# A change to a kernel

A Trainium2 kernel in Tile for eight cores. Each change is traced through the code before it is run; then its result is given, and at the end why.

## The inputs

From the reference program:

~~~python
D_MODEL = 2048
BATCH = 1
SEQ = 256
DEPTH = 2
N_A_LAYERS = DEPTH // 2
N_B_LAYERS = DEPTH - N_A_LAYERS
MLA_HEADS = 16
Q_LORA = 512
KV_LORA = 512
QK_NOPE = 128
QK_ROPE = 64
QK_HEAD = QK_NOPE + QK_ROPE
V_HEAD = 128
MLA_WIDTH = MLA_HEADS * V_HEAD
A_IN_COLS = Q_LORA + KV_LORA + QK_ROPE + MLA_WIDTH
ROPE_THETA = 10000.0
Q_BLOCK = 128
DIL_GROUPS = ((128, 1), (512, 4), (2048, 16))
N_GROUPS = 3
DIL_HEADS = 16
DIL_HEAD_DIM = 128
DIL_WIDTH = DIL_HEADS * DIL_HEAD_DIM
B_Q_COLS = N_GROUPS * DIL_WIDTH
B_IN_COLS = B_Q_COLS + DIL_WIDTH
KV_SHARED_COLS = 2 * N_GROUPS * DIL_WIDTH
LOOKBACK = 128
BAND_BLK = 128
ALIBI_MAX = 8.0
EPS = 1e-6
NEG_INF = -1e30
kernel_name = "yoco_mla_dilated_alibi_hybrid"
_drawn_inputs = setup_float32
def setup_float32(seed: int = 0) -> dict:
    key = jax.random.key(0)
    ks = jax.random.split(key, 20)
    f32 = jnp.float32
    def w(k, shape, fan_in):
        return jax.random.normal(k, shape, f32) * (fan_in ** -0.5)
    def gain(k, shape):
        return 1.0 + 0.02 * jax.random.normal(k, shape, f32)
    nA, nB = N_A_LAYERS, N_B_LAYERS
    return {
        "x": jax.random.normal(ks[0], (BATCH, SEQ, D_MODEL), f32),
        "a_ln": gain(ks[1], (nA, D_MODEL)),
        "a_w_in": w(ks[2], (nA, D_MODEL, A_IN_COLS), D_MODEL),
        "a_ln_q": gain(ks[3], (nA, Q_LORA)),
        "a_w_q_up": w(ks[4], (nA, Q_LORA, MLA_HEADS * QK_HEAD), Q_LORA),
        "a_ln_kv": gain(ks[5], (nA, KV_LORA)),
        "a_w_kv_up": w(ks[6], (nA, KV_LORA, MLA_HEADS * (QK_NOPE + V_HEAD)), KV_LORA),
        "a_q_norm": gain(ks[7], (nA, QK_HEAD)),
        "a_k_norm": gain(ks[8], (nA, QK_HEAD)),
        "a_w_o": w(ks[9], (nA, MLA_WIDTH, D_MODEL), MLA_WIDTH),
        "kv_ln": gain(ks[10], (D_MODEL,)),
        "kv_w": w(ks[11], (D_MODEL, KV_SHARED_COLS), D_MODEL),
        "kv_k_norm": gain(ks[12], (N_GROUPS, DIL_HEAD_DIM)),
        "b_ln": gain(ks[13], (nB, D_MODEL)),
        "b_w_in": w(ks[14], (nB, D_MODEL, B_IN_COLS), D_MODEL),
        "b_q_norm": gain(ks[15], (nB, N_GROUPS, DIL_HEAD_DIM)),
        "b_w_o": w(ks[16], (nB, DIL_WIDTH, D_MODEL), DIL_WIDTH),
    }
def setup_float32(seed=0):
    import zlib
    import numpy as np
    out = dict(_drawn_inputs(seed))
    spreads = {}
    factors = {'a_ln': 8.0,
     'a_ln_q': 8.0,
     'a_ln_kv': 8.0,
     'a_q_norm': 8.0,
     'a_k_norm': 8.0,
     'kv_ln': 8.0,
     'kv_k_norm': 8.0,
     'b_ln': 8.0,
     'b_q_norm': 8.0}
    for name, (base, spread) in spreads.items():
        noise = np.random.default_rng([zlib.crc32(name.encode()), seed]).standard_normal(out[name].shape)
        drawn = base * np.exp(spread * noise) if base else spread * noise
        out[name] = __import__('jax').numpy.asarray(drawn.astype(out[name].dtype))
    for name, factor in factors.items():
        out[name] = (out[name] * factor).astype(out[name].dtype)
    return out
def setup_inputs():
    return {k: jnp.asarray(v).astype(jnp.bfloat16) for k, v in setup_float32(0).items()}
~~~

## The kernel

This version passes the check below.

~~~python
import math
import ml_dtypes
import numpy as np
import concourse.bass as bass
from concourse import mybir
F32 = mybir.dt.float32
F16 = mybir.dt.float16
BF = mybir.dt.bfloat16
ACT = mybir.ActivationFunctionType
ALU = mybir.AluOpType
AX = mybir.AxisListType.X
GROUPS = [list(range(8))]
EPS = 1e-6
NB = 2
KT = 16
DILS = (1, 4, 16)
NEG = -1e30
DEPTH = 4
def input_shard_spec():
    return {}
def _tables():
    p = np.arange(128)
    ident = np.eye(128, dtype=np.float32)
    half = 32
    inv = (10000.0 ** (-np.arange(half, dtype=np.float32) / half)).astype(np.float32)
    rope = []
    for b in range(NB):
        ang = (p + 128 * b).astype(np.float32)[:, None] * inv[None, :]
        c, s = np.cos(ang), np.sin(ang)
        rope += [c, c, -s, s]
    rope = np.concatenate(rope, 1).astype(np.float32)
    i = (128 + p)[:, None]
    j = np.arange(256)[None, :]
    rel = i - j
    mask_a = np.where(rel >= 0, 0.0, NEG).astype(np.float32)
    slopes = 2.0 ** (-8.0 * np.arange(1, 17, dtype=np.float32) / 16.0)
    valid = [(rel >= 0) & (rel % d == 0) & (rel // d <= 128) for d in DILS]
    bias = np.empty((8, 128, 2, 3, 256), np.float32)
    for c in range(8):
        for h in range(2):
            for g in range(3):
                bias[c, :, h, g, :] = np.where(valid[g], -slopes[2 * c + h] * rel, NEG)
    cst = np.concatenate([ident, rope, mask_a], 1).astype(np.float32)
    return ident.astype(ml_dtypes.bfloat16), cst, bias.reshape(8 * 128, 1536)
def kernel(tc, ins, outs):
    nc = tc.nc
    out = outs[0]
    V, S, T = nc.vector, nc.scalar, nc.tensor
    idb_np, cst_np, bias_np = _tables()
    idb_d = nc.inline_tensor(idb_np, name="c_identb")
    cst_d = nc.inline_tensor(cst_np, name="c_consts")
    bias_d = nc.inline_tensor(bias_np, name="c_bias")
    from contextlib import ExitStack
    with ExitStack() as es:
        wp = es.enter_context(tc.sbuf_pool(name="weights", bufs=1))
        ap = es.enter_context(tc.sbuf_pool(name="acts", bufs=1))
        sp = es.enter_context(tc.sbuf_pool(name="small", bufs=2))
        pt = es.enter_context(tc.psum_pool(name="ps_t", bufs=2))
        pm = es.enter_context(tc.psum_pool(name="ps_m", bufs=3))
        psc = es.enter_context(tc.psum_pool(name="ps_s", bufs=1))
        po = es.enter_context(tc.psum_pool(name="ps_o", bufs=1))
        pid = nc.sync.partition_id()
        pidp = nc.gpsimd.partition_id()
        es.enter_context(tc.manual_schedule(engines={mybir.EngineType.PE}))
        def A(shape, dt, name):
            return ap.tile(shape, dt, name=name)
        def W(shape, name, tag=None):
            return wp.tile(shape, BF, name=name, tag=tag or name)
        def tiny(n, name, dt=F32):
            return sp.tile([128, n], dt, name=name, tag=name)
        payc = [A([128, 258], BF, f"payc{b}") for b in range(NB)]
        evc = [A([128, 8, 258], BF, f"evc{b}") for b in range(NB)]
        payo = [A([128, 2, 128], F16, f"payo{b}") for b in range(NB)]
        evo = [A([128, 8, 256], F16, f"evo{b}") for b in range(NB)]
        payh = [A([128, 2, 128], F16, f"payh{b}") for b in range(NB)]
        evh = [A([128, 8, 256], F16, f"evh{b}") for b in range(NB)]
        pays = [A([128, 1], F32, f"pays{b}") for b in range(NB)]
        evs = [A([128, 8, 1], F32, f"evs{b}") for b in range(NB)]
        payg = [A([128, 2, 128], F16, f"payg{b}") for b in range(NB)]
        evg = [evc[b][:, :, 0:256].bitcast(F16) for b in range(NB)]
        payf = [A([128, 256], BF, f"payf{b}") for b in range(NB)]
        evf = [evo[b][:].bitcast(BF) for b in range(NB)]
        S.preload_act_table_set("natural_log_exp_and_others")
        shared = [t[:] for grp in (evc, evo, evh, evs) for t in grp]
        cc = es.enter_context(tc.collective(replica_groups=GROUPS, shared_outs=shared, sems=12))
        sem_it = iter(cc.sems)
        def gather(ev, pay):
            sem = next(sem_it)
            inc = cc.remote_dma_broadcast_einops(ev, pay, remote_sem=sem, repeat="R p f -> S p R f")
            cc.wait_inc(sem, inc, acquire=[ev])
        x_d = ins["x"][0]
        idb = A([128, 128], BF, "idb")
        nc.scalar.dma_start(out=idb[:], in_=idb_d[:, :])
        xt = ap.tile([128, NB, 2048], BF, name="xt", tag="xt")
        w_in = ins["a_w_in"][0].rearrange("(k p) c -> p k c", p=128)
        w_a = W([128, 4096], "w_a", "w_a")
        wc = w_a[:, 0:2048].rearrange("p (k c) -> p k c", k=KT)
        wkv = w_a[:, 2048:4096].rearrange("p (k c) -> p k c", k=4)
        def ldx(b, h):
            nc.sync.dma_start(out=xt[:, b, 1024 * h:1024 * h + 1024], in_=x_d[b * 128:(b + 1) * 128, 1024 * h:1024 * h + 1024])
        ldx(0, 0)
        ldx(0, 1)
        vec = A([62, 128], BF, "vec")
        row = 0
        for nm, n in (("a_ln", 16), ("kv_ln", 16), ("b_ln", 16), ("a_ln_q", 4), ("a_ln_kv", 4),
                      ("kv_k_norm", 3), ("b_q_norm", 3)):
            v_d = ins[nm]
            src = v_d[:, :] if nm == "kv_k_norm" else (v_d[0] if len(v_d.shape) > 1 else v_d[:])
            if len(src.shape) == 1:
                src = src.rearrange("(k p) -> k p", p=128)
            nc.scalar.dma_start(out=vec[row:row + n, :], in_=src)
            row += n
        for h in range(2):
            ks = slice(8 * h, 8 * h + 8)
            nc.sync.dma_start(out=wc[:, ks, :], in_=w_in[:, ks, bass.ds(pid * 128, 128)])
        cst = A([128, 640], F32, "cst")
        nc.scalar.dma_start(out=cst[:], in_=cst_d[:, :])
        gB = A([128, 2, 192], BF, "gB")
        nc.scalar.dma_start(out=gB[:, 0, :], in_=ins["a_q_norm"][0:1, :].to_broadcast([128, 192]))
        nc.scalar.dma_start(out=gB[:, 1, :], in_=ins["a_k_norm"][0:1, :].to_broadcast([128, 192]))
        ldx(1, 0)
        ldx(1, 1)
        chain = []
        def ld(dst, src):
            i = nc.sync.dma_start(out=dst, in_=src)
            if len(chain) >= DEPTH:
                tc.add_manual_dep(i.ins, chain[-DEPTH].ins.name,
                                  mybir.DependencyInfo(mybir.DependencyClass.Sync, mybir.DependencyReason.DATA))
            chain.append(i)
        wg = W([128, KT, 320], "wg", "wg")
        wkv_d = ins["a_w_kv_up"][0].rearrange("(k p) c -> p k c", p=128)
        wq_d = ins["a_w_q_up"][0].rearrange("(k p) c -> p k c", p=128)
        for h in range(4):
            ks = slice(4 * h, 4 * h + 4)
            ld(wg[:, ks, 0:64], w_in[:, ks, 1024:1088])
            ld(wg[:, ks, 64:320], w_in[:, ks, bass.ds(pid * 256 + 1088, 256)])
        for h in range(2):
            ks = slice(2 * h, 2 * h + 2)
            ld(wkv[:, ks], wkv_d[:, ks, bass.ds(pid * 512, 512)])
        wq = W([128, 4, 384], "wq")
        for h in range(2):
            ks = slice(2 * h, 2 * h + 2)
            ld(wq[:, ks], wq_d[:, ks, bass.ds(pid * 384, 384)])
        xs = A([128, NB, 256], BF, "xs")
        ld(xs[:], x_d.rearrange("(b p) c -> p b c", p=128)[:, :, bass.ds(pid * 256, 256)])
        kv_d = ins["kv_w"].rearrange("(k p) (t c) -> p k t c", p=128, t=6)
        bin_d = ins["b_w_in"][0].rearrange("(k p) (t c) -> p k t c", p=128, t=4)
        sl = bass.ds(pid * 256, 256)
        def load_b(dst, src):
            for q in range(4):
                ks = slice(4 * q, 4 * q + 4)
                ld(dst[:, ks], src[:, ks])
        wo = W([128, KT, 256], "wo", "wo")
        load_b(wo[:], ins["a_w_o"][0].rearrange("(k p) c -> p k c", p=128)[:, :, sl])
        wk = W([128, KT, 3, 256], "wk")
        wqb = W([128, KT, 3, 256], "wqb")
        for g in range(3):
            load_b(wk[:, :, g, :], kv_d[:, :, g, sl])
        for g in range(3):
            load_b(wqb[:, :, g, :], bin_d[:, :, g, sl])
        id32 = cst[:, 0:128]
        id16 = A([128, 128], F16, "id16")
        V.tensor_copy(id16[:], idb[:])
        id16q = A([128, 128], F16, "id16q")
        V.tensor_scalar(out=id16q[:], in0=idb[:], scalar1=0.25, scalar2=None, op0=ALU.mult)
        ones = A([128, 1], BF, "ones")
        V.memset(ones[:], 1.0)
        rope_c = [cst[:, 128 + 128 * b:128 + 128 * b + 64] for b in range(NB)]
        rope_s = [cst[:, 192 + 128 * b:192 + 128 * b + 64] for b in range(NB)]
        mask_a = cst[:, 384:640]
        gT = A([128, 62], F32, "gT")
        lnc = A([128, 1], F32, "lnc")
        def rsqrt(dst, src, bias=0.0):
            t = sp.tile([128, 8], F32, name="lnt", tag="lnt")
            n = src.shape[-1]
            S.activation(t[:, 0:n], src, ACT.Ln, bias=bias)
            S.activation(dst, t[:, 0:n], ACT.Exp, scale=-0.5)
        def silu_pre(gps, r, tag):
            nr = tiny(1, "nr")
            V.tensor_scalar(out=nr[:], in0=r, scalar1=-1.0, scalar2=None, op0=ALU.mult)
            e = sp.tile([128, 256], F32, name="sil_e", tag="sil_e")
            S.activation(e[:], gps, ACT.Exp, scale=nr[:])
            V.tensor_scalar(out=e[:], in0=e[:], scalar1=1.0, scalar2=1e18, op0=ALU.add, op1=ALU.min)
            S.activation(e[:], e[:], ACT.Ln)
            S.activation(e[:], e[:], ACT.Exp, scale=-1.0)
            sg = sp.tile([128, 256], F16, name="sil_g", tag="sil_g")
            V.scalar_tensor_tensor(out=sg[:], in0=gps, scalar=r, in1=e[:], op0=ALU.mult, op1=ALU.mult)
            return sg
        def silu_T(sg, dst):
            ps = pt.tile([128, 2, 128], F16, name="sil_p", tag="tp")
            for j in range(2):
                T.transpose(ps[:, j, :], sg[:, 128 * j:128 * j + 128], id16[:])
            S.copy(dst, ps[:])
        xh = ap.tile([128, KT, 256], F16, name="xh", tag="xh")
        xl = ap.tile([128, KT, 256], F16, name="xl", tag="xl")
        sgA = A([128, NB, 2, 128], F16, "sgA")
        krope = A([128, NB, 64], F32, "krope")
        khi = A([128, 3, 256], BF, "khi")
        klo = A([128, 3, 256], BF, "klo")
        vA = A([128, NB, 2, 128], F16, "vA")
        xsT = A([128, 2, 256], F32, "xsT")
        e1s, rxs, ixs, spes, rxq = [], [], [], [], []
        for b in range(NB):
            e1s.append(A([128, 1], F32, f"e1_{b}"))
            rxs.append(A([128, 1], F32, f"rx_{b}"))
            ixs.append(A([128, 1], F32, f"ix_{b}"))
            rxq.append(A([128, 1], F32, f"rxq_{b}"))
            spes.append(A([128, 1], F32, f"spe_{b}"))
        def ropef(dst, src, b, nh):
            c = rope_c[b].unsqueeze(1).to_broadcast([128, nh, 64])
            s0 = rope_s[b][:, 0:32].unsqueeze(1).to_broadcast([128, nh, 32])
            s1 = rope_s[b][:, 32:64].unsqueeze(1).to_broadcast([128, nh, 32])
            t1 = sp.tile([128, 2, 64], F32, name="rp1", tag="rp1")
            t2 = sp.tile([128, 2, 64], F32, name="rp2", tag="rp2")
            V.tensor_tensor(out=t1[:, 0:nh, :], in0=src, in1=c, op=ALU.mult)
            V.tensor_tensor(out=t2[:, 0:nh, 0:32], in0=src[:, :, 32:64], in1=s0, op=ALU.mult)
            V.tensor_tensor(out=t2[:, 0:nh, 32:64], in0=src[:, :, 0:32], in1=s1, op=ALU.mult)
            V.tensor_tensor(out=dst, in0=t1[:, 0:nh, :], in1=t2[:, 0:nh, :], op=ALU.add)
        def a_stage1(b, first=False):
            tk = slice(128 * b, 128 * b + 128)
            cps = pm.tile([128, 128], F32, name="cps", tag="mm")
            def tr(q):
                ps = pt.tile([128, 4, 128], BF, name="xps", tag="tp")
                for i in range(4):
                    k = 4 * q + i
                    T.transpose(ps[:, i, :], xt[:, b, 128 * k:128 * k + 128], idb[:])
                if first and q == 0:
                    pv = po.tile([128, 62], BF, name="pv", tag="o")
                    T.transpose(pv[:], vec[:], idb[0:62, 0:62])
                    V.tensor_copy(gT[:], pv[:])
                    nc.gpsimd.tensor_copy(lnc[:], gT[:, bass.ds(pidp + 48, 1)])
                for i in range(4):
                    k = 4 * q + i
                    S.activation(xh[:, k, tk], ps[:, i, :], ACT.Copy, scale=gT[:, k:k + 1])
                    V.scalar_tensor_tensor(out=xl[:, k, tk], in0=ps[:, i, :], scalar=gT[:, k:k + 1],
                                           in1=xh[:, k, tk], op0=ALU.mult, op1=ALU.subtract)
            def cm(q):
                for k in range(4 * q, 4 * q + 4):
                    T.matmul(cps[:], wc[:, k, :], xh[:, k, tk], start=(k == 0), stop=False)
                    T.matmul(cps[:], wc[:, k, :], xl[:, k, tk], start=False, stop=(k == KT - 1))
            tr(0)
            tr(1)
            cm(0)
            tr(2)
            cm(1)
            tr(3)
            cm(2)
            cm(3)
            sq = sp.tile([128, 128], BF, name="csq", tag="csq")
            S.activation(sq[:], cps[:], ACT.Square)
            V.tensor_scalar(out=payc[b][:, 0:128], in0=cps[:], scalar1=lnc[:], scalar2=None, op0=ALU.mult)
            V.scalar_tensor_tensor(out=payc[b][:, 128:256], in0=cps[:], scalar=lnc[:], in1=payc[b][:, 0:128],
                                   op0=ALU.mult, op1=ALU.subtract)
            ssp = po.tile([128, 1], F32, name="ssp", tag="o")
            T.matmul(ssp[:], sq[:], ones[:], start=True, stop=True)
            V.tensor_copy(payc[b][:, 256:257], ssp[:])
            V.tensor_tensor(out=payc[b][:, 257:258], in0=ssp[:], in1=payc[b][:, 256:257], op=ALU.subtract)
            gather(evc[b][:], payc[b][:])
        def x_stats(b):
            junk = sp.tile([128, 2048], BF, name="xsq", tag="xsq", bufs=1)
            ssx = tiny(1, "ssx")
            S.activation(junk[:], xt[:, b, :], ACT.Square, accum_out=ssx[:])
            V.tensor_scalar(out=ixs[b][:], in0=ssx[:], scalar1=1.0 / 2048, scalar2=EPS, op0=ALU.mult, op1=ALU.add)
            V.tensor_scalar(out=e1s[b][:], in0=ixs[b][:], scalar1=EPS, scalar2=None, op0=ALU.mult)
            rsqrt(rxs[b][:], ixs[b][:])
            V.tensor_scalar(out=rxq[b][:], in0=rxs[b][:], scalar1=192 ** -0.5, scalar2=None, op0=ALU.mult)
        gst = {}
        def a_gate(b):
            tk = slice(128 * b, 128 * b + 128)
            gps = pm.tile([128, 320], F32, name="gps", tag="mm")
            for k in range(KT):
                T.matmul(gps[:], xh[:, k, tk], wg[:, k, :], start=(k == 0), stop=False, skip_group_check=True)
                T.matmul(gps[:, 0:64], xl[:, k, tk], wg[:, k, 0:64], start=False, stop=(k == KT - 1), skip_group_check=True)
            junk2 = sp.tile([128, 64], BF, name="pesq", tag="pesq")
            S.activation(junk2[:], gps[:, 0:64], ACT.Square, scale=rxq[b][:], accum_out=spes[b][:])
            kg = sp.tile([128, 1, 64], F32, name="kg", tag="kg")
            V.scalar_tensor_tensor(out=kg[:, 0, :], in0=gps[:, 0:64], scalar=rxs[b][:], in1=gB[:, 1, 128:192], op0=ALU.mult, op1=ALU.mult)
            ropef(krope[:, b:b + 1, :], kg[:], b, 1)
            gst[b] = silu_pre(gps[:, 64:320], rxs[b][:], f"A{b}")
        def a_gate_T(b):
            tk = slice(128 * b, 128 * b + 128)
            silu_T(gst[b], sgA[:, b])
            ps = pt.tile([128, 2, 128], BF, name="xsp", tag="tp")
            for j in range(2):
                T.transpose(ps[:, j, :], xs[:, b, 128 * j:128 * j + 128], idb[:])
            V.tensor_scalar(out=xsT[:, :, tk], in0=ps[:], scalar1=1.0 / 16, scalar2=None, op0=ALU.mult)
        def softmax(scores, n):
            s = sp.tile([128, 768], F32, name="sbuf_s", tag="sbuf_s")
            (ps, scale, bia) = scores
            m = tiny(1, "mx")
            if len(ps.shape) == 3:
                dst = s[:, 0:n].rearrange("p (g k) -> p g k", g=ps.shape[1])
            else:
                dst = s[:, 0:n]
            if scale is None:
                V.tensor_tensor(out=dst, in0=ps, in1=bia, op=ALU.add)
            else:
                V.scalar_tensor_tensor(out=dst, in0=ps, scalar=scale, in1=bia, op0=ALU.mult, op1=ALU.add)
            V.tensor_reduce(out=m[:], in_=s[:, 0:n], axis=AX, op=ALU.max, negate=True)
            den = tiny(1, "den")
            P = sp.tile([128, 768], F16, name="P", tag="P")
            S.activation(P[:, 0:n], s[:, 0:n], ACT.Exp, bias=m[:], accum_out=den[:])
            dg = sp.tile([128, 128], F16, name="dg", tag="dg")
            V.reciprocal(den[:], den[:])
            V.tensor_scalar(out=dg[:], in0=id16[:], scalar1=den[:], scalar2=None, op0=ALU.mult)
            return P, dg
        def p_transpose(P, dg, n):
            PT = sp.tile([128, 768], F16, name="PT", tag="PT")
            nt = n // 128
            step = 3 if nt == 6 else 4
            for s0 in range(0, nt, step):
                s1 = min(nt, s0 + step)
                pp = pt.tile([128, 512], F32, name="ptp", tag="tp")
                for s in range(s0, s1):
                    T.matmul(pp[:, 128 * (s - s0):128 * (s - s0) + 128], P[:, 128 * s:128 * s + 128], dg[:],
                             start=True, stop=True)
                if s0 == 0:
                    V.tensor_copy(PT[:, 128 * s0:128 * s1], pp[:, 0:128 * (s1 - s0)])
                else:
                    S.copy(PT[:, 128 * s0:128 * s1], pp[:, 0:128 * (s1 - s0)])
            return PT
        def pv_mul(PT, n, vtile, sg, dst):
            nt = n // 128
            o = po.tile([128, 128], F32, name="ops", tag="o")
            for s in range(nt):
                T.matmul(o[:], vtile(s), PT[:, 128 * s:128 * s + 128], start=(s == 0), stop=(s == nt - 1))
            V.scalar_tensor_tensor(out=dst, in0=o[:], scalar=1.0 / 64, in1=sg, op0=ALU.mult, op1=ALU.mult)
        def a_stage2(b):
            nk = 128 * (b + 1)
            qps = pm.tile([128, 2, 192], F32, name="qps", tag="mm")
            kvps = pm.tile([128, 2, 256], F32, name="kvps", tag="mm")
            for i in range(4):
                for hl in range(2):
                    T.matmul(kvps[:], evc[b][:, 4 + i, 128 * hl:128 * hl + 128], wkv[:, i, :],
                             start=(i == 0 and hl == 0), stop=(i == 3 and hl == 1))
            for i in range(4):
                for hl in range(2):
                    T.matmul(qps[:], evc[b][:, i, 128 * hl:128 * hl + 128], wq[:, i, :],
                             start=(i == 0 and hl == 0), stop=(i == 3 and hl == 1))
            red = tiny(2, "red")
            V.tensor_reduce(out=red[:], in_=evc[b][:, :, 256:258].rearrange("p (t r) o -> p t r o", t=2),
                            axis=mybir.AxisListType.XY, op=ALU.add)
            it = tiny(2, "it")
            V.tensor_scalar(out=it[:], in0=red[:], scalar1=1.0 / 512, scalar2=e1s[b][:], op0=ALU.mult, op1=ALU.add)
            tq = tiny(1, "tq")
            V.tensor_scalar(out=tq[:], in0=it[:, 0:1], scalar1=192 * EPS, scalar2=None, op0=ALU.mult)
            w = tiny(1, "w")
            V.tensor_scalar(out=w[:], in0=spes[b][:], scalar1=EPS, scalar2=it[:, 1:2], op0=ALU.add, op1=ALU.mult)
            rkv = tiny(1, "rkv")
            rsqrt(rkv[:], it[:, 1:2])
            sst = tiny(4, "sst")
            jq = sp.tile([128, 192], BF, name="jq", tag="jq")
            R = tiny(8, "R")
            for j in range(2):
                S.activation(jq[:, 0:128], kvps[:, j, 0:128], ACT.Square, scale=192 ** -0.5, accum_out=sst[:, 2 + j:3 + j])
            rsqrt(R[:, 2:4], sst[:, 2:4], w[:])
            kn = sp.tile([128, 2, 128], F32, name="kn", tag="kn", bufs=1)
            kpe = sp.tile([128, 2, 64], F32, name="kpe", tag="kpe", bufs=1)
            for j in range(2):
                V.scalar_tensor_tensor(out=kn[:, j, :], in0=kvps[:, j, 0:128], scalar=R[:, 2 + j:3 + j],
                                       in1=gB[:, 1, 0:128], op0=ALU.mult, op1=ALU.mult)
            V.tensor_scalar(out=R[:, 4:6], in0=R[:, 2:4], scalar1=it[:, 1:2], scalar2=rkv[:], op0=ALU.mult, op1=ALU.mult)
            for j in range(2):
                V.tensor_scalar(out=kpe[:, j, :], in0=krope[:, b, :], scalar1=R[:, 4 + j:5 + j], scalar2=None, op0=ALU.mult)
            qhi = sp.tile([128, 3, 128], BF, name="qhi", tag="qhi", bufs=1)
            qlo = sp.tile([128, 3, 128], BF, name="qlo", tag="qlo", bufs=1)
            tk = slice(128 * b, 128 * b + 128)
            def tsplit(n0, n1, pe, hi, lo):
                ps = pt.tile([128, 3, 128], F32, name="qkp", tag="tp")
                T.transpose(ps[:, 0, :], n0, id32)
                T.transpose(ps[:, 1, :], n1, id32)
                T.transpose(ps[:, 2, :], pe[:].rearrange("p a b -> p (a b)"), id32)
                S.copy(hi, ps[:])
                V.tensor_tensor(out=lo, in0=ps[:], in1=hi, op=ALU.subtract)
            tsplit(kn[:, 0, :], kn[:, 1, :], kpe, khi[:, :, tk], klo[:, :, tk])
            qg = sp.tile([128, 2, 192], F32, name="qg", tag="qg", bufs=1)
            V.tensor_tensor(out=qg[:], in0=qps[:], in1=gB[:, 0, :].unsqueeze(1).to_broadcast([128, 2, 192]), op=ALU.mult)
            qpe = sp.tile([128, 2, 64], F32, name="qpe", tag="qpe", bufs=1)
            ropef(qpe[:], qg[:, :, 128:192], b, 2)
            tsplit(qg[:, 0, 0:128], qg[:, 1, 0:128], qpe, qhi[:], qlo[:])
            for j in range(2):
                S.activation(jq[:], qps[:, j, :], ACT.Square, accum_out=sst[:, j:j + 1])
            rsqrt(R[:, 0:2], sst[:, 0:2], tq[:])
            S.activation(vA[:, b], kvps[:, :, 128:256], ACT.Copy, scale=rkv[:])
            res = []
            for j in range(2):
                sc = psc.tile([128, 256], F32, name="scA", tag="sc")
                pairs = ((qhi, khi), (qhi, klo), (qlo, khi))
                for n, (qa, ka) in enumerate(pairs):
                    T.matmul(sc[:, 0:nk], qa[:, j, :], ka[:, j, 0:nk], start=(n == 0), stop=False)
                for n, (qa, ka) in enumerate(pairs):
                    ps_ = slice(64 * j, 64 * j + 64)
                    T.matmul(sc[:, 0:nk], qa[ps_, 2, :], ka[ps_, 2, 0:nk], start=False, stop=(n == 2))
                res.append(softmax((sc[:, 0:nk], R[:, j:j + 1], mask_a[:, 256 - nk:256]), nk))
            gst["att", b] = res
        def a_stage2b(b):
            nk = 128 * (b + 1)
            res = gst["att", b]
            PTs = [p_transpose(P, dg, nk) for P, dg in res]
            for j in range(2):
                pv_mul(PTs[j], nk, lambda q, j=j: vA[:, q, j, :], sgA[:, b, j, :], payo[b][:, j, :])
            gather(evo[b][:], payo[b][:].rearrange("p a b -> p (a b)"))
        def a_stage3(b):
            tk = slice(128 * b, 128 * b + 128)
            hp = pm.tile([128, 2, 128], F32, name="hp", tag="mm")
            for cb in range(2):
                for k in range(KT):
                    T.matmul(hp[:, cb, :], wo[:, k, 128 * cb:128 * cb + 128], evo[b][:, k // 2, 128 * (k % 2):128 * (k % 2) + 128],
                             start=(k == 0), stop=(k == KT - 1))
            V.scalar_tensor_tensor(out=payh[b][:], in0=hp[:], scalar=4.0, in1=xsT[:, :, tk], op0=ALU.mult, op1=ALU.add)
            gather(evh[b][:], payh[b][:].rearrange("p a b -> p (a b)"))
            sq = sp.tile([128, 2, 128], BF, name="hsq", tag="hsq")
            S.activation(sq[:], payh[b][:], ACT.Square)
            ssp = po.tile([128, 1], F32, name="hss", tag="o")
            for cb in range(2):
                T.matmul(ssp[:], sq[:, cb, :], ones[:], start=(cb == 0), stop=(cb == 1))
            V.tensor_copy(pays[b][:], ssp[:])
            gather(evs[b][:], pays[b][:])
        kTb = A([128, 6, 256], F16, "kTb")
        vB = A([128, NB, 3, 2, 128], F16, "vB")
        sgB = A([128, NB, 2, 128], F16, "sgB")
        class BBlock:
            def __init__(self, b):
                self.b = b
                self.tk = slice(128 * b, 128 * b + 128)
                self.nk = 128 * (b + 1)
                self.hk, self.hb = hk_all[:, b], hb_all[:, b]
                for k in range(KT):
                    src = evh[b][:, k // 2, 128 * (k % 2):128 * (k % 2) + 128]
                    V.tensor_scalar(out=self.hk[:, k, :], in0=src, scalar1=gT[:, 16 + k:17 + k], scalar2=None, op0=ALU.mult)
                    S.activation(self.hb[:, k, :], src, ACT.Copy, scale=gT[:, 32 + k:33 + k])
                mh = tiny(1, "mh")
                V.tensor_reduce(out=mh[:], in_=evs[b][:].rearrange("p r o -> p (r o)"), axis=AX, op=ALU.add)
                V.tensor_scalar(out=mh[:], in0=mh[:], scalar1=1.0 / 2048, scalar2=EPS / 256, op0=ALU.mult, op1=ALU.add)
                self.r16 = tiny(1, "r16")
                rsqrt(self.r16[:], mh[:])
                self.e2 = tiny(1, "e2")
                V.tensor_scalar(out=self.e2[:], in0=mh[:], scalar1=EPS, scalar2=None, op0=ALU.mult)
                self.e2k = tiny(1, "e2k")
                V.tensor_scalar(out=self.e2k[:], in0=mh[:], scalar1=128 * EPS, scalar2=None, op0=ALU.mult)
                self.qTb = sp.tile([128, 6, 128], F16, name="qTb", tag="qTb")
            def chunk(self, parts):
                ps = pm.tile([128, 512], F32, name="bps", tag="mm")
                c0 = 0
                for lhs, rhs in parts:
                    w = rhs(0).free_size()
                    for k in range(KT):
                        T.matmul(ps[:, c0:c0 + w], lhs[:, k, :], rhs(k), start=(k == 0), stop=(k == KT - 1))
                    c0 += w
                return ps
            def norm(self, ps, items):
                n = len(items)
                ss = tiny(4, "bss")
                jb = sp.tile([128, 128], BF, name="jb", tag="jb")
                for i, (isq, t) in enumerate(items):
                    S.activation(jb[:], ps[:, 128 * i:128 * i + 128], ACT.Square, scale=128 ** -0.5 if isq else 1.0,
                                 accum_out=ss[:, i:i + 1])
                nkk = sum(1 for q, _ in items if not q)
                rr = tiny(4, "brr")
                if nkk:
                    rsqrt(rr[:, 0:nkk], ss[:, 0:nkk], self.e2k[:])
                if nkk < n:
                    rsqrt(rr[:, nkk:n], ss[:, nkk:n], self.e2[:])
                nrm = sp.tile([128, 512], F16, name="nrm", tag="nrm")
                for i in range(n):
                    V.tensor_scalar(out=nrm[:, 128 * i:128 * i + 128], in0=ps[:, 128 * i:128 * i + 128],
                                    scalar1=rr[:, i:i + 1], scalar2=None, op0=ALU.mult)
                return nrm
            def norm_T(self, nrm, items):
                n = len(items)
                tp = pt.tile([128, 4, 128], F16, name="btp", tag="tp")
                for i in range(n):
                    T.transpose(tp[:, i, :], nrm[:, 128 * i:128 * i + 128], id16[:])
                for i in range(0, n, 2):
                    isq, t = items[i]
                    dst = self.qTb[:, t:t + 2, :] if isq else kTb[:, t:t + 2, self.tk]
                    gcol = (59 if isq else 56) + t // 2
                    S.activation(dst, tp[:, i:i + 2, :], ACT.Copy, scale=gT[:, gcol:gcol + 1])
            IT = ([(False, 0), (False, 1), (False, 2), (False, 3)],
                  [(False, 4), (False, 5), (True, 0), (True, 1)],
                  [(True, 2), (True, 3), (True, 4), (True, 5)])
            def c0(self):
                self.n0 = self.norm(self.chunk([(self.hk, lambda k: wk[:, k, 0:2, :])]), self.IT[0])
            def t0(self):
                self.norm_T(self.n0, self.IT[0])
            def c1(self):
                self.n1 = self.norm(self.chunk([(self.hk, lambda k: wk[:, k, 2, :]), (self.hb, lambda k: wqb[:, k, 0, :])]), self.IT[1])
            def t1(self):
                self.norm_T(self.n1, self.IT[1])
            def c2(self):
                self.n2 = self.norm(self.chunk([(self.hb, lambda k: wqb[:, k, 1:3, :])]), self.IT[2])
            def t2(self):
                self.norm_T(self.n2, self.IT[2])
            def c3(self):
                b = self.b
                p3 = self.chunk([(self.hb, lambda k: wgb[:, k, :]), (self.hk, lambda k: wv0[:, k, :])])
                self.sg = silu_pre(p3[:, 0:256], self.r16[:], f"B{b}")
                V.tensor_scalar(out=vB[:, b, 0], in0=p3[:, 256:512].rearrange("p (j d) -> p j d", j=2), scalar1=self.r16[:],
                                scalar2=None, op0=ALU.mult)
            def t3(self):
                silu_T(self.sg, sgB[:, self.b])
            def c4(self):
                b = self.b
                p4 = self.chunk([(self.hk, lambda k: wv12[:, k, :, :])])
                V.tensor_scalar(out=vB[:, b, 1], in0=p4[:, 0:256].rearrange("p (j d) -> p j d", j=2), scalar1=self.r16[:],
                                scalar2=None, op0=ALU.mult)
                S.activation(vB[:, b, 2], p4[:, 256:512].rearrange("p (j d) -> p j d", j=2), ACT.Copy, scale=self.r16[:])
            def scores(self, j):
                nk = self.nk
                sc = psc.tile([128, 1024], F32, name="scB", tag="sc")
                for g in range(3):
                    T.matmul(sc[:, nk * g:nk * g + nk], self.qTb[:, 2 * g + j, :], kTb[:, 2 * g + j, 0:nk], start=True, stop=True)
                return softmax((sc[:, 0:3 * nk].rearrange("p (g k) -> p g k", g=3), None, bias[:, j, :, 256 - nk:256]), 3 * nk)
            def ptr(self, pd):
                return p_transpose(pd[0], pd[1], 3 * self.nk)
            def pvm(self, PT, j):
                b, nt = self.b, self.b + 1
                pv_mul(PT, 3 * self.nk, lambda q: vB[:, q % nt, q // nt, j, :], sgB[:, b, j, :], payg[b][:, j, :])
            def send(self):
                gather(evg[self.b], payg[self.b][:].rearrange("p a b -> p (a b)"))
            def proj(self):
                b = self.b
                yp = pm.tile([128, 256], F32, name="yp", tag="mm")
                for k in range(KT):
                    T.matmul(yp[:], evg[b][:, k // 2, 128 * (k % 2):128 * (k % 2) + 128], wo2[:, k, :],
                             start=(k == 0), stop=False, skip_group_check=True)
                for cb in range(2):
                    T.matmul(yp[:, 128 * cb:128 * cb + 128], payh[b][:, cb, :], id16q[:], start=False, stop=(cb == 1),
                             skip_group_check=True)
                S.activation(payf[b][:], yp[:], ACT.Copy, scale=64.0)
                gather(evf[b], payf[b][:])
                nc.sync.dma_start(out=out[0, self.tk, :], in_=evf[b].rearrange("p r c -> p (r c)"))
        a_stage1(0, True)
        a_stage1(1)
        x_stats(0)
        a_gate(0)
        x_stats(1)
        a_stage2(0)
        a_gate(1)
        a_gate_T(0)
        a_stage2b(0)
        a_gate_T(1)
        a_stage2(1)
        a_stage3(0)
        a_stage2b(1)
        hk_all = ap.tile([128, NB, KT, 128], F16, name="hk_all", tag="xh")
        hb_all = ap.tile([128, NB, KT, 128], F16, name="hb_all", tag="xl")
        bias = ap.tile([128, 2, 3, 256], F32, name="bias", tag="xt")
        wgb = W([128, KT, 256], "wgb", "wg")
        load_b(wgb[:, :, :], bin_d[:, :, 3, sl])
        wv12 = W([128, KT, 2, 256], "wv12")
        for g in range(2):
            load_b(wv12[:, :, g, :], kv_d[:, :, 4 + g, sl])
        ld(bias[:], bias_d[bass.ds(pid * 128, 128), :].rearrange("p (h g k) -> p h g k", h=2, g=3))
        wv0 = W([128, KT, 256], "wv0", "w_a")
        load_b(wv0[:, :, :], kv_d[:, :, 3, sl])
        wo2 = W([128, KT, 256], "wo2", "wo")
        load_b(wo2[:, :, :], ins["b_w_o"][0].rearrange("(k p) c -> p k c", p=128)[:, :, sl])
        B0 = BBlock(0)
        B0.c0()
        a_stage3(1)
        B0.c1()
        B0.t0()
        B0.c2()
        B0.t1()
        B0.c3()
        B0.t2()
        s00 = B0.scores(0)
        B0.c4()
        s01 = B0.scores(1)
        B0.t3()
        B1 = BBlock(1)
        B1.c0()
        PT0 = B0.ptr(s00)
        PT1 = B0.ptr(s01)
        B1.c1()
        B0.pvm(PT0, 0)
        B0.pvm(PT1, 1)
        B0.send()
        B1.t0()
        B1.c2()
        B1.t1()
        B1.c3()
        B1.t2()
        s10 = B1.scores(0)
        B0.proj()
        s11 = B1.scores(1)
        B1.t3()
        B1.c4()
        PT0 = B1.ptr(s10)
        PT1 = B1.ptr(s11)
        B1.pvm(PT0, 0)
        B1.pvm(PT1, 1)
        B1.send()
        B1.proj()
~~~

## The check

Each version is built for the chip and then run in the instruction-level simulator with its race detector on. The run must end, and the outputs must be finite and agree with the reference within bounds. A version can fail by a data race, a semaphore race, a deadlock, NaN or inf, wrong values, a read of memory that it has not written, or a refusal by the build. The simulator fills memory that was never written with NaN and refuses most reads of bytes that still belong to an earlier tile. Tile gives a tile its slot at its first write; tiles of one tag take their slots in the order in which the code first writes them, while other ready work may be reordered; a deadlock over slots is found when the kernel is built. The race detector takes semaphore waits and drains, with what follows from them, as order. Queue order serves between TensorE's matmuls and transposes, except in the row-tile case below; on another engine it does not order a compute instruction's write after an earlier compute instruction's read, whatever the distance. It also counts as data races, when nothing orders them, two engines on one PSUM bank and 32-partition quadrant, reads included; two matmuls from different row tiles of one tiling mode into one bank and quadrant; and two Pool instructions in which different Q7 cores both read or both write the same 16 partitions, the cores being counted from each operand's start partition. A wait on an engine's compute instruction covers its earlier compute instructions. Most reads of SBUF or PSUM bytes last written under another tensor's name are refused, padding included.

## Change 1, to the kernel above

~~~diff
--- before.py
+++ after.py
@@ -73,7 +73,9 @@
         payo = [A([128, 2, 128], F16, f"payo{b}") for b in range(NB)]
         evo = [A([128, 8, 256], F16, f"evo{b}") for b in range(NB)]
         payh = [A([128, 2, 128], F16, f"payh{b}") for b in range(NB)]
-        evh = [A([128, 8, 256], F16, f"evh{b}") for b in range(NB)]
+        payk = [A([128, 2, 2, 128], F16, f"payk{b}") for b in range(NB)]
+        evk = [A([128, 8, 256], F16, f"evk{b}") for b in range(NB)]
+        evb = [A([128, 8, 256], F16, f"evb{b}") for b in range(NB)]
         pays = [A([128, 1], F32, f"pays{b}") for b in range(NB)]
         evs = [A([128, 8, 1], F32, f"evs{b}") for b in range(NB)]
         payg = [A([128, 2, 128], F16, f"payg{b}") for b in range(NB)]
@@ -81,28 +83,32 @@
         payf = [A([128, 256], BF, f"payf{b}") for b in range(NB)]
         evf = [evo[b][:].bitcast(BF) for b in range(NB)]
         S.preload_act_table_set("natural_log_exp_and_others")
-        shared = [t[:] for grp in (evc, evo, evh, evs) for t in grp]
-        cc = es.enter_context(tc.collective(replica_groups=GROUPS, shared_outs=shared, sems=12))
+        shared = [t[:] for grp in (evc, evo, evk, evb, evs) for t in grp]
+        cc = es.enter_context(tc.collective(replica_groups=GROUPS, shared_outs=shared, sems=14))
         sem_it = iter(cc.sems)
         def gather(ev, pay):
             sem = next(sem_it)
             inc = cc.remote_dma_broadcast_einops(ev, pay, remote_sem=sem, repeat="R p f -> S p R f")
             cc.wait_inc(sem, inc, acquire=[ev])
         x_d = ins["x"][0]
+        vecA = A([16, 128], BF, "vecA")
+        nc.sync.dma_start(out=vecA[:], in_=ins["a_ln"][0].rearrange("(k p) -> k p", p=128))
         idb = A([128, 128], BF, "idb")
         nc.scalar.dma_start(out=idb[:], in_=idb_d[:, :])
         xt = ap.tile([128, NB, 2048], BF, name="xt", tag="xt")
         w_in = ins["a_w_in"][0].rearrange("(k p) c -> p k c", p=128)
-        w_a = W([128, 4096], "w_a", "w_a")
-        wc = w_a[:, 0:2048].rearrange("p (k c) -> p k c", k=KT)
-        wkv = w_a[:, 2048:4096].rearrange("p (k c) -> p k c", k=4)
+        wc = W([128, KT, 128], "wc", "wc")
+        wkv = W([128, 4, 512], "wkv")
+        for h in range(2):
+            ks = slice(8 * h, 8 * h + 8)
+            nc.sync.dma_start(out=wc[:, ks, :], in_=w_in[:, ks, bass.ds(pid * 128, 128)])
         def ldx(b, h):
             nc.sync.dma_start(out=xt[:, b, 1024 * h:1024 * h + 1024], in_=x_d[b * 128:(b + 1) * 128, 1024 * h:1024 * h + 1024])
         ldx(0, 0)
         ldx(0, 1)
-        vec = A([62, 128], BF, "vec")
+        vec = A([46, 128], BF, "vec")
         row = 0
-        for nm, n in (("a_ln", 16), ("kv_ln", 16), ("b_ln", 16), ("a_ln_q", 4), ("a_ln_kv", 4),
+        for nm, n in (("kv_ln", 16), ("b_ln", 16), ("a_ln_q", 4), ("a_ln_kv", 4),
                       ("kv_k_norm", 3), ("b_q_norm", 3)):
             v_d = ins[nm]
             src = v_d[:, :] if nm == "kv_k_norm" else (v_d[0] if len(v_d.shape) > 1 else v_d[:])
@@ -110,9 +116,6 @@
                 src = src.rearrange("(k p) -> k p", p=128)
             nc.scalar.dma_start(out=vec[row:row + n, :], in_=src)
             row += n
-        for h in range(2):
-            ks = slice(8 * h, 8 * h + 8)
-            nc.sync.dma_start(out=wc[:, ks, :], in_=w_in[:, ks, bass.ds(pid * 128, 128)])
         cst = A([128, 640], F32, "cst")
         nc.scalar.dma_start(out=cst[:], in_=cst_d[:, :])
         gB = A([128, 2, 192], BF, "gB")
@@ -136,7 +139,7 @@
             ld(wg[:, ks, 64:320], w_in[:, ks, bass.ds(pid * 256 + 1088, 256)])
         for h in range(2):
             ks = slice(2 * h, 2 * h + 2)
-            ld(wkv[:, ks], wkv_d[:, ks, bass.ds(pid * 512, 512)])
+            ld(wkv[:, ks, :], wkv_d[:, ks, bass.ds(pid * 512, 512)])
         wq = W([128, 4, 384], "wq")
         for h in range(2):
             ks = slice(2 * h, 2 * h + 2)
@@ -170,6 +173,7 @@
         mask_a = cst[:, 384:640]
         gT = A([128, 62], F32, "gT")
         lnc = A([128, 1], F32, "lnc")
+        gown = A([128, 2, 2], F32, "gown")
         def rsqrt(dst, src, bias=0.0):
             t = sp.tile([128, 8], F32, name="lnt", tag="lnt")
             n = src.shape[-1]
@@ -178,7 +182,7 @@
         def silu_pre(gps, r, tag):
             nr = tiny(1, "nr")
             V.tensor_scalar(out=nr[:], in0=r, scalar1=-1.0, scalar2=None, op0=ALU.mult)
-            e = sp.tile([128, 256], F32, name="sil_e", tag="sil_e")
+            e = sp.tile([128, 256], F32, name="sil_e", tag="sil_e", bufs=1)
             S.activation(e[:], gps, ACT.Exp, scale=nr[:])
             V.tensor_scalar(out=e[:], in0=e[:], scalar1=1.0, scalar2=1e18, op0=ALU.add, op1=ALU.min)
             S.activation(e[:], e[:], ACT.Ln)
@@ -191,8 +195,11 @@
             for j in range(2):
                 T.transpose(ps[:, j, :], sg[:, 128 * j:128 * j + 128], id16[:])
             S.copy(dst, ps[:])
-        xh = ap.tile([128, KT, 256], F16, name="xh", tag="xh")
-        xl = ap.tile([128, KT, 256], F16, name="xl", tag="xl")
+        xT = ap.tile([128, KT, 256], BF, name="xT", tag="xT")
+        wch = W([128, KT, 128], "wch", "wch")
+        wcl = W([128, KT, 128], "wcl", "wcl")
+        wph = W([128, KT, 64], "wph", "wc")
+        wg16 = wg[:].bitcast(F16)
         sgA = A([128, NB, 2, 128], F16, "sgA")
         krope = A([128, NB, 64], F32, "krope")
         khi = A([128, 3, 256], BF, "khi")
@@ -216,51 +223,72 @@
             V.tensor_tensor(out=t2[:, 0:nh, 0:32], in0=src[:, :, 32:64], in1=s0, op=ALU.mult)
             V.tensor_tensor(out=t2[:, 0:nh, 32:64], in0=src[:, :, 0:32], in1=s1, op=ALU.mult)
             V.tensor_tensor(out=dst, in0=t1[:, 0:nh, :], in1=t2[:, 0:nh, :], op=ALU.add)
-        def a_stage1(b, first=False):
+        def warm(n):
+            z = pm.tile([128, 512], F32, name="warm", tag="mm")
+            for i in range(n):
+                T.matmul(z[:], zero[:, 0:128], zero[:], start=True, stop=True)
+        def split_wc(q):
+            for k in range(4 * q, 4 * q + 4):
+                if k % 4 == 3:
+                    V.tensor_scalar(out=wch[:, k, :], in0=wc[:, k, :], scalar1=gT[:, k:k + 1], scalar2=None, op0=ALU.mult)
+                else:
+                    S.activation(wch[:, k, :], wc[:, k, :], ACT.Copy, scale=gT[:, k:k + 1])
+                V.scalar_tensor_tensor(out=wcl[:, k, :], in0=wc[:, k, :], scalar=gT[:, k:k + 1],
+                                       in1=wch[:, k, :], op0=ALU.mult, op1=ALU.subtract)
+        def split_wg():
+            for k in range(KT):
+                V.tensor_scalar(out=wph[:, k, :], in0=wg[:, k, 0:64], scalar1=gT[:, k:k + 1], scalar2=None, op0=ALU.mult)
+                V.scalar_tensor_tensor(out=wg[:, k, 0:64], in0=wg[:, k, 0:64], scalar=gT[:, k:k + 1],
+                                       in1=wph[:, k, :], op0=ALU.mult, op1=ALU.subtract)
+                if k % 2:
+                    V.tensor_scalar(out=wg16[:, k, 64:320], in0=wg[:, k, 64:320], scalar1=gT[:, k:k + 1], scalar2=None, op0=ALU.mult)
+                else:
+                    S.activation(wg16[:, k, 64:320], wg[:, k, 64:320], ACT.Copy, scale=gT[:, k:k + 1])
+        def vec_A():
+            pv = po.tile([128, 16], BF, name="pvA", tag="o")
+            T.transpose(pv[:], vecA[:], idb[0:16, 0:16])
+            V.tensor_copy(gT[:, 0:16], pv[:])
+        def vec_rest():
+            pv = po.tile([128, 46], BF, name="pv", tag="o")
+            T.transpose(pv[:], vec[:], idb[0:46, 0:46])
+            V.tensor_copy(gT[:, 16:62], pv[:])
+            nc.gpsimd.tensor_copy(lnc[:], gT[:, bass.ds(pidp + 48, 1)])
+            nc.gpsimd.tensor_copy(gown[:, 0, :], gT[:, bass.ds(pidp * 2 + 16, 2)])
+            nc.gpsimd.tensor_copy(gown[:, 1, :], gT[:, bass.ds(pidp * 2 + 32, 2)])
+        def x_T(b):
             tk = slice(128 * b, 128 * b + 128)
-            cps = pm.tile([128, 128], F32, name="cps", tag="mm")
-            def tr(q):
+            for q in range(4):
                 ps = pt.tile([128, 4, 128], BF, name="xps", tag="tp")
                 for i in range(4):
                     k = 4 * q + i
                     T.transpose(ps[:, i, :], xt[:, b, 128 * k:128 * k + 128], idb[:])
-                if first and q == 0:
-                    pv = po.tile([128, 62], BF, name="pv", tag="o")
-                    T.transpose(pv[:], vec[:], idb[0:62, 0:62])
-                    V.tensor_copy(gT[:], pv[:])
-                    nc.gpsimd.tensor_copy(lnc[:], gT[:, bass.ds(pidp + 48, 1)])
-                for i in range(4):
-                    k = 4 * q + i
-                    S.activation(xh[:, k, tk], ps[:, i, :], ACT.Copy, scale=gT[:, k:k + 1])
-                    V.scalar_tensor_tensor(out=xl[:, k, tk], in0=ps[:, i, :], scalar=gT[:, k:k + 1],
-                                           in1=xh[:, k, tk], op0=ALU.mult, op1=ALU.subtract)
-            def cm(q):
-                for k in range(4 * q, 4 * q + 4):
-                    T.matmul(cps[:], wc[:, k, :], xh[:, k, tk], start=(k == 0), stop=False)
-                    T.matmul(cps[:], wc[:, k, :], xl[:, k, tk], start=False, stop=(k == KT - 1))
-            tr(0)
-            tr(1)
-            cm(0)
-            tr(2)
-            cm(1)
-            tr(3)
-            cm(2)
-            cm(3)
+                if q % 2:
+                    V.tensor_copy(xT[:, 4 * q:4 * q + 4, tk], ps[:])
+                else:
+                    S.copy(xT[:, 4 * q:4 * q + 4, tk], ps[:])
+        def a_stage1(b):
+            tk = slice(128 * b, 128 * b + 128)
+            cps = pm.tile([128, 128], F32, name="cps", tag="mm")
+            for k in range(KT):
+                T.matmul(cps[:], wch[:, k, :], xT[:, k, tk], start=(k == 0), stop=False)
+                T.matmul(cps[:], wcl[:, k, :], xT[:, k, tk], start=False, stop=(k == KT - 1))
             sq = sp.tile([128, 128], BF, name="csq", tag="csq")
-            S.activation(sq[:], cps[:], ACT.Square)
             V.tensor_scalar(out=payc[b][:, 0:128], in0=cps[:], scalar1=lnc[:], scalar2=None, op0=ALU.mult)
             V.scalar_tensor_tensor(out=payc[b][:, 128:256], in0=cps[:], scalar=lnc[:], in1=payc[b][:, 0:128],
                                    op0=ALU.mult, op1=ALU.subtract)
+            S.activation(sq[:], cps[:], ACT.Square)
             ssp = po.tile([128, 1], F32, name="ssp", tag="o")
             T.matmul(ssp[:], sq[:], ones[:], start=True, stop=True)
             V.tensor_copy(payc[b][:, 256:257], ssp[:])
             V.tensor_tensor(out=payc[b][:, 257:258], in0=ssp[:], in1=payc[b][:, 256:257], op=ALU.subtract)
             gather(evc[b][:], payc[b][:])
         def x_stats(b):
-            junk = sp.tile([128, 2048], BF, name="xsq", tag="xsq", bufs=1)
-            ssx = tiny(1, "ssx")
-            S.activation(junk[:], xt[:, b, :], ACT.Square, accum_out=ssx[:])
-            V.tensor_scalar(out=ixs[b][:], in0=ssx[:], scalar1=1.0 / 2048, scalar2=EPS, op0=ALU.mult, op1=ALU.add)
+            ssx = tiny(2, "ssx")
+            for h in range(2):
+                junk = sp.tile([128, 768], F32, name="xsq", tag="sbuf_s")
+                S.activation(junk[:, 0:512].bitcast(BF), xt[:, b, 1024 * h:1024 * h + 1024], ACT.Square, accum_out=ssx[:, h:h + 1])
+            V.tensor_tensor(out=ixs[b][:], in0=ssx[:, 0:1], in1=ssx[:, 1:2], op=ALU.add)
+            V.tensor_scalar(out=ixs[b][:], in0=ixs[b][:], scalar1=1.0 / 2048, scalar2=EPS, op0=ALU.mult, op1=ALU.add)
             V.tensor_scalar(out=e1s[b][:], in0=ixs[b][:], scalar1=EPS, scalar2=None, op0=ALU.mult)
             rsqrt(rxs[b][:], ixs[b][:])
             V.tensor_scalar(out=rxq[b][:], in0=rxs[b][:], scalar1=192 ** -0.5, scalar2=None, op0=ALU.mult)
@@ -269,8 +297,9 @@
             tk = slice(128 * b, 128 * b + 128)
             gps = pm.tile([128, 320], F32, name="gps", tag="mm")
             for k in range(KT):
-                T.matmul(gps[:], xh[:, k, tk], wg[:, k, :], start=(k == 0), stop=False, skip_group_check=True)
-                T.matmul(gps[:, 0:64], xl[:, k, tk], wg[:, k, 0:64], start=False, stop=(k == KT - 1), skip_group_check=True)
+                T.matmul(gps[:, 64:320], xT[:, k, tk], wg16[:, k, 64:320], start=(k == 0), stop=False, skip_group_check=True)
+                T.matmul(gps[:, 0:64], xT[:, k, tk], wph[:, k, :], start=False, stop=False, skip_group_check=True)
+                T.matmul(gps[:, 0:64], xT[:, k, tk], wg[:, k, 0:64], start=False, stop=(k == KT - 1), skip_group_check=True)
             junk2 = sp.tile([128, 64], BF, name="pesq", tag="pesq")
             S.activation(junk2[:], gps[:, 0:64], ACT.Square, scale=rxq[b][:], accum_out=spes[b][:])
             kg = sp.tile([128, 1, 64], F32, name="kg", tag="kg")
@@ -349,7 +378,7 @@
             rkv = tiny(1, "rkv")
             rsqrt(rkv[:], it[:, 1:2])
             sst = tiny(4, "sst")
-            jq = sp.tile([128, 192], BF, name="jq", tag="jq")
+            jq = sp.tile([128, 192], BF, name="jq", tag="jq", bufs=1)
             R = tiny(8, "R")
             for j in range(2):
                 S.activation(jq[:, 0:128], kvps[:, j, 0:128], ACT.Square, scale=192 ** -0.5, accum_out=sst[:, 2 + j:3 + j])
@@ -408,7 +437,10 @@
                     T.matmul(hp[:, cb, :], wo[:, k, 128 * cb:128 * cb + 128], evo[b][:, k // 2, 128 * (k % 2):128 * (k % 2) + 128],
                              start=(k == 0), stop=(k == KT - 1))
             V.scalar_tensor_tensor(out=payh[b][:], in0=hp[:], scalar=4.0, in1=xsT[:, :, tk], op0=ALU.mult, op1=ALU.add)
-            gather(evh[b][:], payh[b][:].rearrange("p a b -> p (a b)"))
+            for g, ev in ((0, evk), (1, evb)):
+                for cb in range(2):
+                    V.tensor_scalar(out=payk[b][:, g, cb, :], in0=payh[b][:, cb, :], scalar1=gown[:, g, cb:cb + 1], scalar2=None, op0=ALU.mult)
+                gather(ev[b][:], payk[b][:, g].rearrange("p a b -> p (a b)"))
             sq = sp.tile([128, 2, 128], BF, name="hsq", tag="hsq")
             S.activation(sq[:], payh[b][:], ACT.Square)
             ssp = po.tile([128, 1], F32, name="hss", tag="o")
@@ -424,11 +456,8 @@
                 self.b = b
                 self.tk = slice(128 * b, 128 * b + 128)
                 self.nk = 128 * (b + 1)
-                self.hk, self.hb = hk_all[:, b], hb_all[:, b]
-                for k in range(KT):
-                    src = evh[b][:, k // 2, 128 * (k % 2):128 * (k % 2) + 128]
-                    V.tensor_scalar(out=self.hk[:, k, :], in0=src, scalar1=gT[:, 16 + k:17 + k], scalar2=None, op0=ALU.mult)
-                    S.activation(self.hb[:, k, :], src, ACT.Copy, scale=gT[:, 32 + k:33 + k])
+                self.hk = evk[b][:].rearrange("p r (c t) -> p (r c) t", c=2)
+                self.hb = evb[b][:].rearrange("p r (c t) -> p (r c) t", c=2)
                 mh = tiny(1, "mh")
                 V.tensor_reduce(out=mh[:], in_=evs[b][:].rearrange("p r o -> p (r o)"), axis=AX, op=ALU.add)
                 V.tensor_scalar(out=mh[:], in0=mh[:], scalar1=1.0 / 2048, scalar2=EPS / 256, op0=ALU.mult, op1=ALU.add)
@@ -530,30 +559,35 @@
                 S.activation(payf[b][:], yp[:], ACT.Copy, scale=64.0)
                 gather(evf[b], payf[b][:])
                 nc.sync.dma_start(out=out[0, self.tk, :], in_=evf[b].rearrange("p r c -> p (r c)"))
-        a_stage1(0, True)
+        vec_A()
+        for q in range(4):
+            split_wc(q)
+        x_T(0)
+        a_stage1(0)
+        vec_rest()
+        x_T(1)
         a_stage1(1)
+        split_wg()
         x_stats(0)
+        x_stats(1)
         a_gate(0)
-        x_stats(1)
+        a_gate(1)
         a_stage2(0)
-        a_gate(1)
         a_gate_T(0)
+        a_gate_T(1)
         a_stage2b(0)
-        a_gate_T(1)
         a_stage2(1)
         a_stage3(0)
         a_stage2b(1)
-        hk_all = ap.tile([128, NB, KT, 128], F16, name="hk_all", tag="xh")
-        hb_all = ap.tile([128, NB, KT, 128], F16, name="hb_all", tag="xl")
         bias = ap.tile([128, 2, 3, 256], F32, name="bias", tag="xt")
         wgb = W([128, KT, 256], "wgb", "wg")
         load_b(wgb[:, :, :], bin_d[:, :, 3, sl])
+        wv0 = ap.tile([128, KT, 256], BF, name="wv0", tag="xT")
+        load_b(wv0[:, :, :], kv_d[:, :, 3, sl])
+        ld(bias[:], bias_d[bass.ds(pid * 128, 128), :].rearrange("p (h g k) -> p h g k", h=2, g=3))
         wv12 = W([128, KT, 2, 256], "wv12")
         for g in range(2):
             load_b(wv12[:, :, g, :], kv_d[:, :, 4 + g, sl])
-        ld(bias[:], bias_d[bass.ds(pid * 128, 128), :].rearrange("p (h g k) -> p h g k", h=2, g=3))
-        wv0 = W([128, KT, 256], "wv0", "w_a")
-        load_b(wv0[:, :, :], kv_d[:, :, 3, sl])
         wo2 = W([128, KT, 256], "wo2", "wo")
         load_b(wo2[:, :, :], ins["b_w_o"][0].rearrange("(k p) c -> p k c", p=128)[:, :, sl])
         B0 = BBlock(0)
~~~

### Trace

1. The diff, hunk by hunk.
- `evh` becomes `evk` and `evb`, with a new payload `payk`; `shared` grows and `sems` goes 12 to 14.
- `vecA` [16,128] takes the `a_ln` rows; `vec` shrinks to 46 rows.
- `w_a` splits into `wc` and `wkv`; the `wc` loads move earlier.
- `gown` [128,2,2] is new. `sil_e` and `jq` go to one buffer.
- `xh`/`xl` become one `xT`; `wch`, `wcl` and `wph` (tag "wc") are new; `wg16` is a bitcast of `wg`.
- `warm`, `split_wc`, `split_wg`, `vec_A`, `vec_rest` and `x_T` are new; `a_stage1` is rewritten.
- `x_stats` goes by halves in tag "sbuf_s". `a_gate` uses three matmuls per k.
- `a_stage3` scales the payload and gathers it twice; `BBlock` reads `evk`/`evb` directly.
- The calls are reordered; `wv0` moves to tag "xT".

2. Semaphores: are 14 enough? Gathers per block are evc, evo, evk, evb, evs, evg and evf, seven, times two blocks. `next(sem_it)` is called 14 times, equal to `sems=14`. `evg` and `evf` are views of `evc` and `evo`, both in `shared`.

3. Space, in bytes per partition, with small tiles rounded to 32.
- Weights: wc 4096, wkv 4096, wg 10240, wq 3072, wo 8192, wk 24576, wqb 24576, wch 4096, wcl 4096, wv12 16384. Sum 103424.
- Acts: payc 1088, evc 8256, payo 1024, evo 8192, payh 1024, payk 2048, evk 8192, evb 8192, evs 64, pays 64, payg 1024, payf 1024, vecA 256, idb 256, xt 8192, vec 256, cst 2560, gB 768, xs 1024, id16 and id16q 512, gT 256, xT 8192, sgA 1024, krope 512, khi and klo 3072, vA 1024, xsT 2048, kTb 3072, vB 3072, sgB 1024, and 416 for ones, lnc, gown and ten statistics. Sum 77728.
- Small: 18 tiny tags at 64 give 1152; the rest (sil_e 1024, sil_g 1024, rp1/rp2 2048, csq 512, pesq 256, kg 512, sbuf_s 6144, P 3072, dg 512, PT 3072, jq 384, kn 1024, kpe 512, qhi/qlo 1536, qg 1536, qpe 512, hsq 1024, qTb 3072, jb 512, nrm 2048) give 30336. Sum 31488.
- Total 212640. The Trainium skill's SBUF page gives about 208 KiB usable, 212992 bytes. It fits with little to spare, if no unseen allocation takes more.

4. Gains: who writes `gT` before each reader? `vec_A` transposes `vecA` with `idb[0:16, 0:16]` and writes `gT[:, 0:16]`. `split_wc` at k=0, 7 and 15 reads `gT[:, 0:1]`, `gT[:, 7:8]` and `gT[:, 15:16]`, all within those columns. `split_wg` uses the same sixteen. Columns 16 to 61 come from `vec_rest`, by `V.tensor_copy(gT[:, 16:62], pv[:])`; their row offsets are the old ones less 16, so kv_ln is still 16, b_ln 32, a_ln_q 48, kv_k_norm 56 and b_q_norm 59.

5. `lnc`: is it written before its first read? Its only writer is `nc.gpsimd.tensor_copy(lnc[:], gT[:, bass.ds(pidp + 48, 1)])`, now inside `vec_rest`. Its readers are in `a_stage1`: `V.tensor_scalar(out=payc[b][:, 0:128], in0=cps[:], scalar1=lnc[:], ...)` and the `scalar_tensor_tensor` after it. The calls run `vec_A()`, four `split_wc(q)`, `x_T(0)`, `a_stage1(0)`, `vec_rest()`, `x_T(1)`, `a_stage1(1)`. So at b=0 the two VectorE instructions are traced with `lnc[:]` as an operand while nothing has written it. Before the change the write sat inside `a_stage1(0, True)` after the first transpose group, ahead of the payload lines.

6. Can scheduling put the write first? Dependencies are taken from the access history in the order of the code. At `a_stage1(0)` the history of `lnc` is empty, so no edge makes the read wait. The later Pool write comes behind that read as a write after a read. The `ssp` and `pv` tiles of tag "o", with one buffer, add to that order: `pv` is first written after `ssp` is finished with, and PE is in manual order with the `ssp` matmul ahead of `pv`'s transpose. The `gT` columns 48 to 55 that feed `lnc` therefore do not exist yet either. The read meets bytes of a tile with no write and no slot, on every schedule. At b=1 the order is right, but the b=0 read comes first.

7. `gown`: written twice in `vec_rest`, from columns `pidp * 2 + 16` and `pidp * 2 + 32`, at most 32 and 48 exclusive. First read in `a_stage3(0)`, well after. Each core writes and reads its own partitions on Pool; the operands are all SBUF. This one closes on the code order.

8. Splits. `wph` shares tag "wc" with `wc` and is first written in `split_wg`, after the last `wc` read in `split_wc(3)`; the old tile is released by then. In `split_wg` the residue is written over `wg[:, k, 0:64]` element for element, after `wph` took the rounded product. `wg16` covers the same bytes of the same tensor, 2-byte to 2-byte, so the name is unchanged.

9. PSUM in `a_gate`: k=0 starts on columns 64:320 with `start=True`, clearing the bits of the whole bank. The `wph` matmul at k=0 then finds columns 0:64 clear and overwrites, and the `wg` one adds. As the Trainium skill's PSUM page describes the zero region, this sums correctly through k=15.

10. `x_stats`: two halves of 1024 BF land in `junk[:, 0:512].bitcast(BF)`, 2048 bytes, inside the 3072-byte slot; `ssx` holds two sums, added next. `warm` names `zero`, which is nowhere defined, but `warm` is never called. `BBlock`'s `(r c)` view of `evk` gives k = 2r + c, the old `k // 2`, `k % 2` indexing.

11. Weighing. Space, semaphores, PSUM bits and tag reuse come out clean. The fault is the read of `lnc` in `a_stage1(0)` ahead of its only write in `vec_rest()`, certain on every schedule and early in the program. If it were let through, the NaN fill would enter `payc[0]`, but the unwritten read comes before that. The forecast is a failure by a read of memory that was never written, with NaN in the payload or a refusal at build as the lesser chances.

Verdict before the run: it reads memory that it has not written, or goes out of bounds (chance of passing: 3 in 100).

### Result

The version read memory that it had not written, or went out of bounds.

~~~text
concourse.bass_interp.WorkerFailure: Worker process crashed during simulation: 1 (exit code 1), 2 (exit code 1), 3 (exit code 1), 4 (exit code 1), 6 (exit code 1), 7 (exit code 1), 8 (exit code 1)
Worker 1 raised RuntimeError: Attempt to read data for sbuf tensor lnc_228 (id: 48) accessed memory that's uninitialized
(The other workers' errors are in this exception's `raised`, and on stderr.)
~~~

## Trying a fix

Step 5 found this fault: the message's `lnc_228` is the tile `lnc`, read in `a_stage1(0)` before `vec_rest()` writes it. The repair must place that Pool write first; moving the call does so for both blocks and keeps `vec_A()` separate.

~~~diff
--- before.py
+++ after.py
@@ -564,6 +564,6 @@
             split_wc(q)
         x_T(0)
+        vec_rest()
         a_stage1(0)
-        vec_rest()
         x_T(1)
         a_stage1(1)
~~~

`vec_rest()` now writes `gT[:, 16:62]` and then `lnc` before the payload reads. In tag "o" the order becomes `pvA`, `pv`, `ssp`, each finished before the next, so one buffer suffices. Space and the 14 gathers do not change. The remaining risk is a second fault in the rewritten gate, the in-place `wg16` scaling or the two new gathers, which the early stop hid; the recount finds none. Chance of passing: 85 in 100.

The patched version passed the check.

The run confirms that `lnc` is written before its readers in both blocks and that no second fault stops the version; it was not run on a chip. The patch cures the fault and keeps every part of the change. It gives up an overlap: in PE's manual order the matmuls of `a_stage1(0)` now stand behind `pv`'s transpose, which waits for the `vec` loads. By the code, calling `vec_rest()` before `x_T(0)` would serve too (not run).

## Why change 1 failed

The rule comes from the check: a VectorE read of memory that nothing has written is refused. Tile orders accesses as the code traces them, so a read traced first has no write to wait for. In the passing kernel the payload lines were protected because the `lnc` write stood earlier in `a_stage1(0, True)`, after the first transposes.

A chip would be harmed too (not run): by the code, the first 256 columns of block 0's payload would be scaled by whatever bytes lay in `lnc`, and gathered to every core through `evc`.

The trace in hindsight. The forecast was right, by the right cause. Step 5 decided it, and step 6 showed that no edge could bring the write forward. One false phrase stands in step 6, "a tile with no write and no slot": the build finished and the simulator names an sbuf tensor with an id, so the tile had a place and lacked only the write. The space sums in step 3 recount to 103424, 77728, 31488 and 212640. The first run settles step 11's lesser chances: it ended on the unwritten read, not on NaN in the payload or a refusal by the build. The patched version then passed with the space, the 14 semaphores, the splits and the gate of steps 2, 3, 8 and 9 unchanged.

To carry over. When a change moves a tile's only write out of one helper into another, list that tile's readers and check, in the order of the calls, that the new helper is traced before the first of them, for the first block as well as the later ones.
